# A change to a kernel

A Trainium2 kernel in Tile. Each change is traced through the code before it is run; then its result is given, and at the end why.

## The inputs

From the reference program:

~~~python
D_MODEL = 1024
BATCH = 1
SEQ = 1024
DEPTH = 1
DEC_BATCH = 8
DEC_SEQ = 8
PAST_LEN = 512
PAGE_SIZE = 128
HEAD_DIM = 64
RW_DIM = D_MODEL // 4
RW_HEADS = RW_DIM // HEAD_DIM
W_LORA = 64
A_LORA = 64
G_LORA = 128
RW_PROJ = 3 * RW_DIM + W_LORA + A_LORA + G_LORA
CONV_DIM = D_MODEL // 4
CONV_GROUPS = CONV_DIM // HEAD_DIM
CONV_K = 3
SB_DIM = D_MODEL // 2
SB_HEADS = SB_DIM // HEAD_DIM
SB_BIAS_INIT = -8.0
MIX_DIM = RW_DIM + CONV_DIM + SB_DIM
IN_COLS = RW_PROJ + 3 * CONV_DIM + 3 * SB_DIM
D_FF = 4 * D_MODEL
PLE_DIM = 256
Q_BLOCK = 128
RMS_EPS = 1e-6
GN_EPS = 64e-5
kernel_name = 'hybrid_rwkv7_shortconv_stickbreak_step'
~~~

The reference program's inputs, by name, type and shape:

~~~text
x_prompt: float32 [1, 1024, 1024]
x_sample: float32 [8, 8, 1024]
cache_k: float32 [1, 40, 128, 8, 64]
cache_v: float32 [1, 40, 128, 8, 64]
state_wkv: float32 [1, 8, 4, 64, 64]
state_shift: float32 [1, 8, 1024]
state_conv: float32 [1, 8, 2, 256]
page_table: int32 [8, 4]
p_prompt: float32 [1, 1, 1024, 256]
p_sample: float32 [1, 8, 8, 256]
g_mix: float32 [1, 1024]
w_in: float32 [1, 1024, 3328]
mu_shift: float32 [1, 1024]
w0: float32 [1, 256]
w2: float32 [1, 64, 256]
a0: float32 [1, 256]
a2: float32 [1, 64, 256]
g2: float32 [1, 128, 256]
k_k: float32 [1, 256]
k_a: float32 [1, 256]
r_k: float32 [1, 4, 64]
gn_w: float32 [1, 256]
gn_b: float32 [1, 256]
conv_w: float32 [1, 3, 256]
q_gain: float32 [1, 64]
k_gain: float32 [1, 64]
sb_bias: float32 [1, 8]
w_out: float32 [1, 1024, 1024]
g_mlp: float32 [1, 1024]
w_up: float32 [1, 1024, 4096]
w_down: float32 [1, 4096, 1024]
g_ple: float32 [1, 1024]
w_ple_gate: float32 [1, 1024, 1024]
w_ple_proj: float32 [1, 256, 1024]
~~~

## The kernel

This version passes the check below. Parts that the changes do not touch are left out, as marked.

~~~python
import itertools
import math
from contextlib import ExitStack
import concourse.bass as bass
import concourse.tile as tile
from concourse import mybir
from concourse._compat import with_exitstack
from concourse.masks import make_identity
import concourse._compat as _compat
def _warn_once_fixed(msg, *args, **kwargs):
    kwargs.pop("level", None)
_compat.warn_once_per_call_stack = _warn_once_fixed
_compat.log.warn_once_per_call_stack = _warn_once_fixed
bass.log.warn_once_per_call_stack = _warn_once_fixed
F32 = mybir.dt.float32
F32R = mybir.dt.float32r
I32 = mybir.dt.int32
AF = mybir.ActivationFunctionType
ALU = mybir.AluOpType
AX = mybir.AxisListType
PSUM = bass.MemoryType.PSUM
DRAM = bass.MemoryType.DRAM
D = 1024
NP = 1024
NB = 8
NJ = 8
NS = NB * NJ
T = NP + NS
CH = ((0, 384), (384, 384), (768, 320))
C0 = math.exp(-0.5)
RMS_EPS = 1e-6
GN_EPS = 64e-5
PAGES = 4
NA = 15
AA = 2
CA = (5, 4)
AB_ = 2
@with_exitstack
def hybrid_step(ctx: ExitStack, tc: tile.TileContext, I, O):
    nc = tc.nc
    V, S, G, PE, SP = nc.vector, nc.scalar, nc.gpsimd, nc.tensor, nc.sync
    (y_prompt, y_sample, k_prompt, v_prompt, wkv_prompt, shift_prompt, conv_prompt,
     k_sample, v_sample, wkv_sample, shift_sample, conv_sample) = O
    def f(t):
        return t.bitcast(F32)
    def split(dst_hi, dst_lo, src):
        S.copy(dst_hi, src)
        V.tensor_sub(dst_lo, src, f(dst_hi))
    consts = ctx.enter_context(tc.tile_pool(name="consts", bufs=1))
    dram = ctx.enter_context(tc.tile_pool(name="dram", bufs=1, space=DRAM))
    psum = ctx.enter_context(tc.tile_pool(name="psum", bufs=1, space=PSUM))
    def banks(*ids):
        turn = itertools.cycle(ids)
        def take():
            i = next(turn)
            return psum.tile([128, 512], F32, name=f"b{i}", bufs=1)
        return take
# ... lines 58 to 63 left out
    def bigs(pool, name):
        return [pool.tile([128, 4, T], F32R, name=f"{name}{g}", tag="big", bufs=4) for g in range(2)]
    ar_s = dram.tile([3, 2, 128, T], F32, name="ar_s")
    bk_s = dram.tile([2, 2, 128, T], F32, name="bk_s")
    bon_s = dram.tile([2, 128, T], F32, name="bon_s")
    g_s = dram.tile([2, 128, T], F32, name="g_s")
    stk_s = dram.tile([2, 8, 2, 64, NP], F32, name="stk_s")
    v_s = dram.tile([8, 8, 128, 128], F32, name="v_s")
    new_s = [dram.tile([NS, 512], F32, name=f"new{n}") for n in range(3)]
    l_s = dram.tile([16, 4, 64, 64], F32, name="l_s"), dram.tile([1, 4, 64, 64], F32, name="l_s1")
    t_s = dram.tile([2, 16, 4, 2, 32, 32], F32, name="t_s"), dram.tile([4, 1, 4, 2, 16, 16], F32, name="t_s1")
    mix_s = dram.tile([8, 128, T], F32, name="mix_s")
    xp_in = I["x_prompt"][0]
    xs_in = I["x_sample"].rearrange("b j d -> (b j) d")
    hpool = tc.alloc_tile_pool(name="hT", bufs=1)
    hT = bigs(hpool, "h_hi"), bigs(hpool, "h_lo")
    wpool = tc.alloc_tile_pool(name="w_in", bufs=1, reuse_waits="tile")
    rp = tc.alloc_tile_pool(name="rw", bufs=1, reuse_waits="tile")
    km = tc.alloc_tile_pool(name="wkv_masks", bufs=1, side="right", reuse_waits="tile")
    xpool = tc.alloc_tile_pool(name="x", bufs=1, side="right", reuse_waits="tile")
    def x_tile(i):
        r = 128 if i < 8 else NS
        xt = xpool.tile([128, D], F32, name="xt", bufs=4)
        SP.dma_start(xt[:r], xp_in[i * 128:i * 128 + 128, :] if i < 8 else xs_in)
        return xt, r
    xts = [x_tile(0)]
    gbc = xpool.tile([128, D], F32, name="gbc")
# ... lines 91 to 93 left out
    ident = consts.tile([128, 128], F32)
    make_identity(nc, ident)
    ident_r = consts.tile([128, 128], F32R)
    G.tensor_copy(ident_r, ident)
    bones = consts.tile([128, 128], F32)
# ... lines 99 to 101 left out
    onesq = consts.tile([128, 128], F32)
    G.memset(onesq, 1.0)
    eps_rms = consts.tile([128, 1], F32)
    G.memset(eps_rms, RMS_EPS)
    eps_kk = consts.tile([128, 1], F32)
    G.memset(eps_kk, 1e-12)
    eps_gn = consts.tile([128, 1], F32)
    G.memset(eps_gn, GN_EPS)
    def P1(name, i=0):
        return par[:, col[name] + i:col[name] + i + 1]
    pcs = consts.tile([128, 2, 24], F32)
    class Weights:
        def __init__(self, pool):
            self.pool = pool
        def load(self, src, nk=8, ncol=256, tag="w", sub=None):
            wh = self.pool.tile([128, nk * ncol], F32R, name="wh", tag=tag + "h", bufs=2)
            wl = self.pool.tile([128, nk * ncol], F32R, name="wl", tag=tag + "l", bufs=2)
            wh3, wl3 = (w[:, :nk * ncol].rearrange("p (k c) -> p k c", k=nk) for w in (wh, wl))
            step = max(1, 1024 // ncol)
            for k0 in range(0, nk, step):
                n = min(step, nk - k0)
                raw = self.pool.tile([128, 1024], F32, name="wr", bufs=2)
# ... lines 124 to 129 left out
    def gemm_t(ps, w, m, x, t0, n, nk=8):
        wh, wl = w
        xh, xl = x
        c = slice(m * 128, m * 128 + 128)
        for k in range(nk):
            a, b = xh[k // 4][:, k % 4, t0:t0 + n], xl[k // 4][:, k % 4, t0:t0 + n]
            PE.matmul(ps[:, :n], wh[:, k, c], a, start=(k == 0), stop=False)
            PE.matmul(ps[:, :n], wh[:, k, c], b, start=False, stop=False)
            PE.matmul(ps[:, :n], wl[:, k, c], a, start=False, stop=(k == nk - 1))
    w_in = I["w_in"][0]
    W = Weights(wpool)
    def w_cols(c0):
        return W.load(w_in[:, c0:c0 + 256])
    S.activation(pcs[:, 0, 0:1], eps_rms, AF.Sqrt)
    for i in range(9):
# ... lines 145 to 149 left out
        st = xpool.tile([128, 2], F32, name="st", bufs=5)
        h = xpool.tile([128, D], F32, name="h", bufs=3)
        S.activation(h[:r], xt[:r], AF.Square, accum_out=st[:r, 0:1])
        S.activation(st[:r, 1:2], st[:r, 0:1], AF.Sqrt, bias=eps_rms[:r], scale=1.0 / D)
        rs = xpool.tile([128, 1], F32, name="rs", bufs=5)
# ... lines 155 to 168 left out
    prow = consts.tile([nrows, 128], F32)
# ... lines 170 to 176 left out
    par = consts.tile([128, nrows], F32)
# ... lines 178 to 180 left out
    om = consts.tile([128, 10], F32)
    V.tensor_scalar(om[:, 0:8], par[:, col["mu_shift"]:col["mu_shift"] + 8], -1.0, 1.0, op0=ALU.mult, op1=ALU.add)
    V.tensor_scalar(om[:, 8:10], par[:, col["k_a"]:col["k_a"] + 2], -1.0, 1.0, op0=ALU.mult, op1=ALU.add)
    mfull = km.tile([128, 2, 2, 64], F32, name="mfull")
# ... lines 185 to 198 left out
    lvl = km.tile([128, 64], F32, name="lvl")
# ... lines 200 to 202 left out
    id128 = km.tile([128, 64], F32, name="id128")
    for s in range(2):
        G.tensor_copy(id128[64 * s:64 * s + 64, :], ident[64 * s:64 * s + 64, 64 * s:64 * s + 64])
    bp = tc.alloc_tile_pool(name="wkv_base", bufs=1, side="right", reuse_waits="tile")
    def wkv_products(j, am, bm):
        for c0 in (0, 8, 16):
# ... lines 209 to 215 left out
            LT = bp.tile([128, 8, 64], F32, name="LT", bufs=2)
# ... lines 217 to 221 left out
    def wkv_base(pool, nc_, BS, l_s, t_s, tags=("Z", "X", "Q"), bufs=(1, 1, 1)):
        na = 64 // BS
        np_ = nc_ * 4
        P_ = slice(0, na * np_)
        Z = pool.tile([128, BS, BS], F32, name="base_Z", tag=tags[0], bufs=bufs[0])
        X = pool.tile([128, 2, BS, BS], F32, name="base_X", tag=tags[1], bufs=bufs[1])
        Q = pool.tile([128, BS * BS // 4], F32, name="base_Q", tag=tags[2], bufs=bufs[2])
# ... lines 229 to 242 left out
    LW = NP + 2 + NB * (NJ + 2)
    def pe_tile(name, dtype=F32):
        return rp.tile([128, LW], dtype, name=name, tag="pe", bufs=12)
# ... lines 246 to 253 left out
    shT = rp.tile([128, 8, NB], F32, name="shT")
# ... lines 255 to 260 left out
    reset = rp.tile([128, T], F32, name="reset")
# ... lines 262 to 264 left out
    last = rp.tile([9, 1024], F32, name="last")
# ... lines 266 to 288 left out
    def lora(dst, i, j, prods, func, bias):
        c = slice(j * 128, j * 128 + 128)
        for t0, n in CH:
            ps = tr()
            for k, (lhs, p, rhs) in enumerate(prods):
                PE.matmul(ps[:, :n], lhs[p, i, c], rhs[p, t0:t0 + n], start=k == 0, stop=k == len(prods) - 1)
            if func is None:
                S.copy(dst[:, t0:t0 + n], ps[:, :n])
            else:
                S.activation(dst[:, t0:t0 + n], ps[:, :n], func, bias=bias)
# ... lines 299 to 318 left out
    for j in range(2):
# ... lines 320 to 327 left out
        rk = rp.tile([128, 9, 2], F32, name="rk", bufs=2)
# ... lines 329 to 331 left out
        for a in range(2):
            rb = pe_tile("rb", F32R)
            rbs.append((rb, rp.tile([128, 2, 64], F32R, name=f"rb8{a}")))
# ... lines 335 to 388 left out
    sbp = tc.alloc_tile_pool(name="sb", bufs=1, reuse_waits="tile")
    def hp(h):
        return slice(64 * (h % 2), 64 * (h % 2) + 64)
    def h4(t, n=256):
        return t[:, :n].rearrange("p (h c) -> p h c", h=4)
    def j2(t, n=128):
        return t[:, :n].rearrange("p (j c) -> p j c", j=2)
    def wkv_local(cs, res, local, sample=False):
        ne = len(cs)
        E = range(ne)
        P_ = slice(0, 64 * ne)
        def es(e):
            return slice(64 * e, 64 * e + 64)
        def ks(e):
            return slice(64 - 64 * e, 128 - 64 * e)
        ar = kp.tile([128, ne, 2, 3, 64], F32, name="ar", bufs=1 if sample else 3)
        bk = kp.tile([128, ne, 2, 2, 64], F32, name="bk", bufs=1 if sample else 3)
        TT = kp.tile([128, 4, 2, 64], F32, name="TT", bufs=1 if sample else 3)
# ... lines 407 to 416 left out
        BS = 16 if sample else 32
# ... lines 418 to 421 left out
        def R(e, p=slice(0, 128)):
            return ar[p, e, :, 2 * e, :]
        AB = kp.tile([128, ne, 4, 192], F32, name="AB", bufs=1 if sample else 3)
# ... lines 425 to 437 left out
        pn = local()
# ... lines 439 to 443 left out
        UV = kp.tile([128, ne, 4, 64], F32, name="UV", bufs=1 if sample else 3)
        pn = local()
# ... lines 446 to 456 left out
        X = kp.tile([128, 4, 64], F32, name="X", bufs=1 if sample else 2)
        S.copy(X[P_], h4(px)[P_])
        if not sample:
            LM = kp.tile([128, 4, 64], F32, name="LM", bufs=1 if sample else 2)
# ... lines 461 to 467 left out
            Y1 = kp.tile([128, 4, 64], F32, name="Y1", bufs=1 if sample else 2)
# ... lines 469 to 487 left out
        Wm = kp.tile([128, 4, 64], F32, name="Wm", bufs=1 if sample else 2)
        V.tensor_copy(Wm[P_], p4[P_, :, 64:128])
        yield
        Rm = kp.tile([128, ne, 2, 64], F32, name="Rm", bufs=1 if sample else 3)
        FT = kp.tile([128, ne, 2, 64], F32, name="FT", bufs=1 if sample else 3)
# ... lines 493 to 503 left out
    def wkv_out(c0, n, Yg, chain):
        N = 2 * n
        t_ = slice(c0, c0 + n)
        gt = kp.tile([128, 2, n], F32, name="gt", bufs=1)
        SP.dma_start(gt[:, :, :n], g_s[:, :, t_].rearrange("j p t -> p j t"))
        bt = kp.tile([128, 2, n], F32, name="bt", bufs=1)
# ... lines 510 to 512 left out
        yc = kp.tile([128, 2, n], F32, name="yc", bufs=2)
# ... lines 514 to 516 left out
        sq = kp.tile([128, 2, n], F32, name="sqy", bufs=1)
# ... lines 518 to 521 left out
        S.activation(sv, j2(pv, N), AF.Sqrt, bias=eps_gn, scale=1.0 / 64)
# ... lines 523 to 531 left out
    def wkv_chain(c, AB, UV, Wm, Rm, FT):
        py = ybank()
# ... lines 534 to 539 left out
        PG = kp.tile([128, 2, 2, 64], F32, name="PG", bufs=2)
        V.tensor_mul(PG, g4, pcs[:, :, c:c + 2].rearrange("p j e -> p e j")[:, :, :, None].to_broadcast([128, 2, 2, 64]))
        yield
        for e in range(2):
# ... lines 544 to 556 left out
            Sn = kp.tile([128, 2, 64], F32, name="St", bufs=3)
# ... lines 558 to 562 left out
        Yg = kp.tile([128, 2, 128], F32, name="Yg", bufs=2)
# ... lines 564 to 566 left out
    def run(*gens):
        gens = list(gens)
        while gens:
            for g in list(gens):
                if next(g, gens) is gens:
                    gens.remove(g)
    def wkv_prompt_chunks():
        ready = {}
        def locals_(pairs, bank, wait):
            for _ in range(wait):
                yield
            for c in pairs:
                res = []
                yield from wkv_local((c, c + 1), res, bank)
                ready[c] = res
        def chains():
            for c in range(0, 16, 2):
                while c not in ready:
                    yield
                yield from wkv_chain(c, *ready.pop(c))
# ... lines 587 to 593 left out
        ot = kp.tile([128, 2, 64], F32, name="St", bufs=3)
# ... lines 595 to 597 left out
    def wkv_sample_chunk(bank):
        sp = kp
        wkv_base(kp, 1, 16, l_s[1], t_s[1], ("um", "GS", "um"), (2, 1, 2))
        bm = sp.tile([128, NB, 64], F32, name="bm")
# ... lines 602 to 609 left out
        S0 = sp.tile([128, 2, NB, 64], F32, name="S0")
        for j in range(2):
            pt = bank()
            s_in = sp.tile([128, NB, 64], F32, name="s_in", tag="um", bufs=2)
# ... lines 614 to 623 left out
        Yg = kp.tile([128, 2, 64], F32, name="Yg")
        py = bank()
# ... lines 626 to 635 left out
        for j in range(2):
            pg, pf = bank(), bank()
            ums = []
            for h in (2 * j, 2 * j + 1):
                um = sp.tile([128, NB, 64], F32, name="um", tag="um", bufs=2)
# ... lines 641 to 644 left out
            for h in (2 * j, 2 * j + 1):
                bmk = sp.tile([64, NB, 64], F32, name="bmk", bufs=1)
                V.tensor_mul(bmk, AB[0:64, 0, h, None, 0:64].to_broadcast([64, NB, 64]), bm[0:64])
                PE.matmul(pf[hp(h), :], Wm[0:64, h, :], bmk.rearrange("p b k -> p (b k)"), start=True, stop=True)
            FT = sp.tile([128, NB, 64], F32, name="FTs", tag="um", bufs=2)
            V.tensor_add(FT, pf.rearrange("p (b k) -> p b k", b=NB), id128[:, None, :].to_broadcast([128, NB, 64]))
            GS = sp.tile([128, NB, 64], F32, name="GS", bufs=1)
# ... lines 652 to 664 left out
            so = sp.tile([128, NB, 64], F32, name="so", tag="um", bufs=2)
# ... lines 666 to 669 left out
    kp = tc.alloc_tile_pool(name="wkv", bufs=1, side="right", reuse_waits="tile")
    wkv_prompt_chunks()
    kp.release()
    kp = tc.alloc_tile_pool(name="wkv_s", bufs=1, side="right", reuse_waits="tile")
    ap = tc.alloc_tile_pool(name="att_a", bufs=1, side="right", reuse_waits="tile")
    SB0 = 1792
    gains = sbp.tile([128, 2, 64], F32, name="gains")
    gainT = sbp.tile([128, 2], F32, name="gainT")
# ... lines 678 to 686 left out
    def project(hf, n, w, i0):
# ... lines 688 to 697 left out
        nat = sbp.tile([128, 2, 256], F32, name="nat", bufs=5)
# ... lines 699 to 702 left out
        if n < 2:
            sq = sbp.tile([128, 512], F32, name="sq", bufs=1)
            S.square(sq[:, :256 * ni], ps)
            ss = sbp.tile([128, 8], F32, name="ss", bufs=3)
# ... lines 707 to 711 left out
    def keep(hf, n, i0, nat):
# ... lines 713 to 715 left out
        if n == 1 or n == 0 and i0 == 8:
            out = sbp.tile([128, 2, 256], F32, name="kg", bufs=2)
# ... lines 718 to 727 left out
        if n == 2 and i0 < 8:
            for i in range(2):
                src = nat[:, i].rearrange("p (h d) -> p h d", h=4)
                spl = sbp.tile([128, 4, 128], F32R, name="spl", tag="st", bufs=4)
# ... lines 732 to 734 left out
    def stack(hf, n, i0, nat):
# ... lines 736 to 741 left out
        S.activation(raw, pt, AF.Copy, scale=gainT[:, n:n + 1])
        hl = [sbp.tile([128, 512], F32R, name=f"st{e}", tag="st", bufs=4) for e in "hl"]
# ... lines 744 to 765 left out
    def attention(ap, q0, q1, zbank, wbank, obank, AHEAD):
        bias = ap.tile([128, 2, 8], F32, name="bias")
# ... lines 768 to 771 left out
        def prep(h):
            stk = []
            for name, n, r0 in (("k", 1, 0), ("q", 0, 256 * q0), ("x", 0, 256 * q0)):
                r = slice(r0, 256 * q1)
                o = ap.tile([128, 256 * q1 - r0], F32R, name=f"stk_{name}", bufs=2)
# ... lines 777 to 782 left out
            vs = ap.tile([128, 2 * q1, 128], F32R, name="vs", bufs=2)
# ... lines 784 to 786 left out
        def weights(h, qb):
            kk, qa, qx, _ = heads[h]
            for i in (2 * qb, 2 * qb + 1):
                L = 128 * (i + 1)
                q = slice(i * 128 - 256 * q0, i * 128 + 128 - 256 * q0)
                beta = ap.tile([128, 256 * q1], F32, name="beta", bufs=2 * AHEAD + 2)
                keep = ap.tile([128, 256 * q1 + 1], F32, name="keep", bufs=3 if q0 else 2)
                G.memset(keep[:, L:L + 1], 1.0)
                for c0 in range(0, L, 512):
                    n = min(512, L - c0)
                    pz = zbank()
                    PE.matmul(pz[:, :n], qa[:, q], kk[:, c0:c0 + n], start=True, stop=False)
                    PE.matmul(pz[:, :n], qx[:, q], kk[:, c0:c0 + n], start=False, stop=True)
                    S.activation(beta[:, c0:c0 + n], pz[:, :n], AF.Sigmoid, bias=bias[:, 0, h:h + 1])
                    S.activation(keep[:, c0:c0 + n], pz[:, :n], AF.Sigmoid, bias=bias[:, 1, h:h + 1], scale=-1.0)
                for t, fill in ((keep, 1.0), (beta, 0.0)):
                    own = t[:, L - 128:L]
                    G.affine_select(own, own, pattern=[[-1, 128]], compare_op=ALU.is_ge, fill=fill, base=-1,
                                    channel_multiplier=1)
                V.tensor_tensor_scan(keep[:, 0:L][:, ::-1], keep[:, 0:L][:, ::-1], onesq[:, 0:1].to_broadcast([128, L]),
                                     1.0, op0=ALU.mult, op1=ALU.mult)
                (G if i % 2 and q0 else V).tensor_mul(beta[:, 0:L], beta[:, 0:L], keep[:, 1:L + 1])
                wts[h, i] = beta
        def values(h, qb):
# ... lines 811 to 815 left out
            for g in range(qb + 1):
                pw = wbank()
                wh = ap.tile([128, 2, 256], F32R, name="wth", bufs=2)
                wl = ap.tile([128, 2, 256], F32R, name="wtl", bufs=2)
# ... lines 820 to 831 left out
                for e in range(2):
                    kt = 2 * g + e
                    c = slice(128 if kt == last_kt else 0, 256)
                    PE.matmul(po[:, c], vs[:, kt, :], wh[:, e, c], start=kt == 0, stop=False)
                    PE.matmul(po[:, c], vs[:, kt, :], wl[:, e, c], start=False, stop=kt == last_kt)
            o32 = ap.tile([128, 256], F32, name="o32", bufs=2)
            S.copy(o32[d], po[64 - 64 * s:128 - 64 * s, 0:256])
# ... lines 839 to 850 left out
    cv = tc.alloc_tile_pool(name="cv", bufs=1, reuse_waits="tile")
    gemm_cv = banks(0, 1)
    def convolution():
        cst = cv.tile([16, 256], F32, name="cst")
# ... lines 855 to 858 left out
        for j in range(2):
            t = cv.tile([128, LW], F32, name="cc", bufs=2)
# ... lines 861 to 867 left out
        for j in range(2):
            u = cv.tile([128, LW], F32, name="ue", bufs=2)
# ... lines 870 to 887 left out
            cl = cv.tile([9, 2, 128], F32, name="cl", bufs=2)
# ... lines 889 to 891 left out
            y = cc[j]
            S.activation(y[:, 0:LW - 2], u[:, 2:LW], AF.Copy, scale=P1("conv_w", 4 + j))
            V.scalar_tensor_tensor(y[:, 0:LW - 2], u[:, 1:LW - 1], P1("conv_w", 2 + j), y[:, 0:LW - 2],
                                   op0=ALU.mult, op1=ALU.add)
            V.scalar_tensor_tensor(y[:, 0:LW - 2], u[:, 0:LW - 2], P1("conv_w", j), y[:, 0:LW - 2],
                                   op0=ALU.mult, op1=ALU.add)
        w = W.load(w_in[:, CV0:CV0 + 256])
        for j in range(2):
# ... lines 900 to 911 left out
            SP.dma_start(mix_s[2 + j][:, NP:T], ue[j][:, 0:NS])
    wkv_sample_chunk(banks(2))
    conv, att = convolution(), attention(ap, 0, 2, banks(3, 4), banks(5, 6), banks(7), AA)
    run(*[conv] * CA[0], *[att] * CA[1])
    cv.release()
    wpool.release()
    hpool.release()
    wpool = tc.alloc_tile_pool(name="w_mlp", bufs=1, reuse_waits="tile")
    xpa = tc.alloc_tile_pool(name="x_a", bufs=1, reuse_waits="tile")
    hpa = tc.alloc_tile_pool(name="h_a", bufs=1, reuse_waits="tile")
    wka = tc.alloc_tile_pool(name="work_a", bufs=1, reuse_waits="tile")
    class Pieces:
        def __init__(self, nk):
            self.kp = min(nk, 4)
            self.cp = 512 // self.kp
            self.hl = {}
        def __call__(self, e, k, m):
            c = 128 * m
            t = self.hl[k // self.kp, c // self.cp][e].rearrange("p (k c) -> p k c", k=self.kp)
            return t[:, k % self.kp, c % self.cp:c % self.cp + 128]
    def raw_weights(src, k0, kp, c0, nc_, raw=None):
        if raw is None:
            raw = wpool.tile([128, 1024], F32, name="wr", bufs=2)
        r3 = raw[:, :kp * nc_].rearrange("p (k c) -> p k c", k=kp)
        SP.dma_start(r3, src[k0 * 128:(k0 + kp) * 128, c0:c0 + nc_].rearrange("(k p) c -> p k c", p=128))
        return r3
    def split_piece(src, sub=None, pool=None, tag="w", bufs=10):
        hl = [(pool or wpool).tile([128, 512], F32R, name=f"{tag}{e}", bufs=bufs) for e in "hl"]
        h3, l3 = (t.rearrange("p (k c) -> p k c", k=src.shape[1]) for t in hl)
        S.copy(h3, src)
        (sub or G).tensor_sub(l3, src, f(h3))
        return hl
    def load(src, nk, ncol, sub=None):
        w = Pieces(nk)
        kp, cp = w.kp, w.cp
        for c0 in range(0, ncol, 2 * cp):
            n = min(2 * cp, ncol - c0)
            for k0 in range(0, nk, kp):
                r3 = raw_weights(src, k0, kp, c0, n)
                for c in range(0, n, cp):
                    w.hl[k0 // kp, (c0 + c) // cp] = split_piece(r3[:, :, c:c + cp], sub)
        return w
    def gemm_p(ps, w, m, x, t0, n, nk=8):
        xh, xl = x
        for k in range(nk):
            a, b = xh[k // 4][:, k % 4, t0:t0 + n], xl[k // 4][:, k % 4, t0:t0 + n]
            PE.matmul(ps[:, :n], w(0, k, m), a, start=(k == 0), stop=False)
            PE.matmul(ps[:, :n], w(0, k, m), b, start=False, stop=False)
            PE.matmul(ps[:, :n], w(1, k, m), a, start=False, stop=(k == nk - 1))
    W_ = PAGES * 128 + NS
    krows = I["cache_k"][0].rearrange("p s h d -> (p s) (h d)")
    vrows = I["cache_v"][0].rearrange("p s h d -> (p s) (h d)")
    fetched = [None]
    def page_rows(pool):
        idx = pool.tile([128, 32], I32, name="idx")
        pti = pool.tile([128, 32], I32, name="pti")
        src = I["page_table"]
        SP.dma_start(pti, bass.AP(tensor=src.tensor, offset=src.offset, ap=[[0, 128], [1, 32]]))
        io = pool.tile([128, 32], I32, name="io")
        G.iota(io, pattern=[[0, 32]], base=0, channel_multiplier=1)
        V.tensor_scalar(idx, pti, 128, None, op0=ALU.mult)
        V.tensor_add(idx, idx, io)
        def page(pool, name, rows_, b, n, bufs):
            t = pool.tile([128, 512], F32, name=name, bufs=bufs)
            fetched[0] = G.indirect_dma_start(
                out=t, out_offset=None, in_=rows_,
                in_offset=bass.IndirectOffsetOnAxis(ap=idx[:, b * PAGES + n:b * PAGES + n + 1], axis=0))
            return t
        return page
    def row_constants(pool):
        qi = pool.tile([128, 1], I32, name="qi")
        G.iota(qi, pattern=[[0, 1]], base=0, channel_multiplier=1)
        def bits(mask, scale):
            i = pool.tile([128, 1], I32, name="qm_i", bufs=2)
            V.tensor_scalar(i, qi, mask, None, op0=ALU.bitwise_and)
            t = pool.tile([128, 1], F32, name=f"bits{mask}")
            V.tensor_copy(t, i)
            if scale != 1.0:
                V.tensor_scalar(t, t, scale, None, op0=ALU.mult)
            return t
        qm, lo, pick, rq = bits(7, 1.0), bits(16, 0.5), bits(24, 0.125), bits(103, 1.0)
        pair, head = bits(96, 0.0625), bits(8, 0.125)
        hi = pool.tile([128, 1], F32, name="hi")
        V.tensor_add(hi, lo, qm)
        V.tensor_add(head, head, pair)
        kj = pool.tile([128, 4, 8], F32, name="kj")
        G.iota(kj, pattern=[[32, 4], [1, 8]], base=0, channel_multiplier=0, allow_small_or_imprecise_dtypes=True)
        ej = pool.tile([128, 16], F32, name="ej")
        G.iota(ej, pattern=[[1, 16]], base=0, channel_multiplier=0, allow_small_or_imprecise_dtypes=True)
        before = pool.tile([128, 2, 16], F32, name="before")
        V.tensor_scalar(before[:, 0], ej, lo, None, op0=ALU.is_ge)
        V.tensor_scalar(before[:, 1], ej, hi, None, op0=ALU.is_lt)
        V.tensor_mul(before[:, 0], before[:, 0], before[:, 1])
        neg = pool.tile([128, 4, NS], F32, name="neg")
        G.memset(neg, -1.0e30)
        for bp in range(4):
            V.tensor_scalar(neg[:, bp, 16 * bp:16 * bp + 16], before[:, 0], 1.0e30, -1.0e30, op0=ALU.mult, op1=ALU.add)
        own = pool.tile([128, 4], F32, name="own")
        V.tensor_scalar(own, ej[:, 0:4], pick, None, op0=ALU.is_equal)
        same = pool.tile([128, 32], F32, name="same")
        V.tensor_scalar(same, kj.rearrange("p r q -> p (r q)"), rq, None, op0=ALU.is_equal)
        db = pool.tile([128, 2], F32, name="db")
        biases = pool.tile([128, 2, 8], F32, name="biases")
# ... lines 1015 to 1018 left out
        V.reduce_sum(db[:, 0:1], biases[:, 0], axis=AX.X)
        V.tensor_scalar(db[:, 1:2], db[:, 0:1], -1.0, None, op0=ALU.mult)
        return db, neg, own, same
    def decode():
        nat = []
        for n in range(3):
            t = dp.tile([64, 4, 128], F32, name=f"d{n}")
# ... lines 1026 to 1028 left out
        Qb = dp.tile([128, 4, NB, 32], F32, name="Qb")
        G.memset(Qb, 0.0)
        kT = dp.tile([128, 4, NS], F32, name="kT")
# ... lines 1032 to 1042 left out
        def scores(ps, bp, keys):
            for e in range(2):
                for r in range(4):
                    PE.matmul(ps[32 * r:32 * r + 32, :], Qb[:, r, 2 * bp + e, :], keys[e][:, r, :], start=e == 0,
                              stop=e == 1)
# ... lines 1048 to 1051 left out
        o32 = dp.tile([128, 4, NS], F32, name="do32")
        for bp in range(4):
            kts = []
            for s in range(2):
                b = 2 * bp + s
                KT = dp.tile([128, 4, 512], F32, name="KT", bufs=3)
# ... lines 1058 to 1066 left out
            beta = dp.tile([128, W_], F32, name="dbeta", bufs=2)
            keep = dp.tile([128, W_ + 1], F32, name="dkeep", bufs=2)
            G.memset(keep[:, W_:W_ + 1], 1.0)
            for src_, c, n in ((pz, 0, 512), (neg[:, bp, :], 512, NS)):
                S.activation(beta[:, c:c + n], src_, AF.Sigmoid, bias=db[:, 0:1])
                S.activation(keep[:, c:c + n], src_, AF.Sigmoid, bias=db[:, 1:2], scale=-1.0)
            V.tensor_tensor_scan(keep[:, 0:W_][:, ::-1], keep[:, 0:W_][:, ::-1], onesq[:, 0:1].to_broadcast([128, W_]),
                                 1.0, op0=ALU.mult, op1=ALU.mult)
            V.tensor_mul(beta, beta, keep[:, 1:W_ + 1])
            wT = dp.tile([128, 5, 128], F32, name="wT", bufs=2)
# ... lines 1077 to 1096 left out
            ow = dp.tile([128, 4, 64], F32, name="ow", bufs=2)
# ... lines 1098 to 1105 left out
    class Part:
        def __init__(self, xpool, pool, hpool, t0, n, chunks):
            self.pool, self.hpool, self.t0, self.n, self.chunks = pool, hpool, t0, n, chunks
            self.x = xpool.tile([128, 8, n], F32, name="x")
            self.ntmp, self.nbig = 4, n
            self.tiles = range(t0 // 128, -(-(t0 + n) // 128))
        def big(self, name):
            return [[self.hpool.tile([128, 4, self.nbig], F32R, name=f"{name}{e}{g}", tag="big", bufs=4)[:, :, :self.n]
                     for g in range(2)] for e in "hl"]
        def act(self, name, dtype):
            return self.pool.tile([128, 2, self.n], dtype, name=name, tag="act", bufs=4)
        def tmp(self, name):
            return self.pool.tile([128, 512], F32, name=name, tag="tmp", bufs=self.ntmp)
        def load_mix(self, ms):
            t0, n = self.t0, self.n
            if ms[0] == 0:
                self.h = self.big("m")
            for m in ms:
                t = self.act("mixl", F32)[:, 0, :]
                SP.dma_start(t, mix_s[m][:, t0:t0 + n])
                hi, lo = (self.h[e][m // 4][:, m % 4, :] for e in range(2))
                S.copy(hi, t)
                V.tensor_sub(lo, t, f(hi))
        def load_x(self, bank):
            t0 = self.t0
            for i in self.tiles:
                r = 128 if i < 8 else NS
                for g in range(2):
                    xt = self.tmp("xr")
                    c = slice(g * 512, g * 512 + 512)
                    SP.dma_start(xt[:r], xp_in[i * 128:i * 128 + 128, c] if i < 8 else xs_in[:, c])
                    pt = bank().rearrange("p (k t) -> p k t", k=4)
                    for k in range(4):
                        PE.transpose(pt[:, k, :r], xt[:r, k * 128:k * 128 + 128], ident[:r, :r])
                    S.copy(self.x[:, 4 * g:4 * g + 4, i * 128 - t0:i * 128 - t0 + r], pt[:, :, :r])
        def norm(self, gain, bank, wide=False, pool=False):
            self.h = self.big("n")
            for m in range(8):
                hi, lo = (self.h[e][m // 4][:, m % 4, :] for e in range(2))
                if pool:
                    t = self.tmp("xg")[:, :self.n]
                    S.activation(t, self.x[:, m], AF.Copy, scale=P1(gain, m))
                    S.copy(hi, t)
                    G.tensor_sub(lo, t, f(hi))
                    continue
                S.activation(hi, self.x[:, m], AF.Copy, scale=P1(gain, m))
                V.scalar_tensor_tensor(lo, self.x[:, m], P1(gain, m), f(hi), op0=ALU.mult, op1=ALU.subtract)
            self.rms(bank, wide)
        def rms(self, bank, wide=False):
            sums, sq = self.act("sums", F32), [self.act("sq", F32) for _ in range(2)]
            for m in range(8):
                t = sums[:, m] if m < 2 else sq[m // 2 % 2][:, m % 2]
                S.square(t, self.x[:, m])
                if m >= 2:
                    (G, V)[m % 2].tensor_add(sums[:, m % 2], sums[:, m % 2], t)
            V.tensor_add(sums[:, 0], sums[:, 0], sums[:, 1])
            self.rb = self.pool.tile([128, self.n], F32, name="rb", bufs=1)
            if not wide:
                n, ni = self.n, len(self.tiles)
                ps = bank()
                for i in range(ni):
                    e = min(n, 128 * i + 128)
                    PE.matmul(ps[:, i:i + 1], sums[:, 0, e - 128:e], onesq[:, 0:1], start=True, stop=True)
                rs = self.pool.tile([128, ni], F32, name="rs", bufs=2)
                S.activation(rs, ps[:, :ni], AF.Sqrt, bias=eps_rms, scale=1.0 / D)
                V.reciprocal(rs, rs)
                for t0 in range(0, n, 512):
                    r = min(512, n - t0)
                    ps = bank()
                    for i in range(t0 // 128, -(-(t0 + r) // 128)):
                        c = min(128, n - 128 * i)
                        PE.matmul(ps[:, 128 * i - t0:128 * i - t0 + c], rs[:, i:i + 1].to_broadcast([128, 128]),
                                  ident[:, 128 - c:], start=True, stop=True)
                    S.copy(self.rb[:, t0:t0 + r], ps[:, :r])
            else:
                for t0, n in self.chunks:
                    ps = bank()
                    PE.matmul(ps[:, :n], onesq, sums[:, 0, t0:t0 + n], start=True, stop=True)
                    S.activation(self.rb[:, t0:t0 + n], ps[:, :n], AF.Sqrt, bias=eps_rms, scale=1.0 / D)
                    V.reciprocal(self.rb[:, t0:t0 + n], self.rb[:, t0:t0 + n])
        def operands(self, gain, ids, pool, bufs, direct=False):
            n = self.n // 2
            out = {}
            for i in ids:
                t = pool.tile([128, 4, 2 * n], F32R, name=f"op{i}", tag="big", bufs=bufs)
                out[i] = t.rearrange("p k t -> p (k t)").rearrange("p (e k t) -> p e k t", e=2, k=4)
            need = set(ids)
            for k in range(4):
                if direct:
                    for i in ids:
                        m, t = {11: (k, slice(0, n)), 21: (4 + k, slice(0, n)), 22: (4 + k, slice(n, 2 * n))}[i]
                        hi = out[i][:, 0, k]
                        S.activation(hi, self.x[:, m, t], AF.Copy, scale=P1(gain, m))
                        V.scalar_tensor_tensor(out[i][:, 1, k], self.x[:, m, t], P1(gain, m), f(hi), op0=ALU.mult,
                                               op1=ALU.subtract)
                    continue
                h = self.act("hk", F32)
                for e in range(2):
                    S.activation(h[:, e], self.x[:, 4 * e + k], AF.Copy, scale=P1(gain, 4 * e + k))
                t = self.act("tk", F32)
                val = {11: h[:, 0, :n], 21: h[:, 1, :n], 22: h[:, 1, n:], 1: t[:, 0, :n], 2: t[:, 0, n:],
                       3: t[:, 1, :n], 4: t[:, 1, n:]}
                if need & {1, 2, 4}:
                    V.tensor_sub(val[1], h[:, 0, n:], val[11])
                if need & {2, 4}:
                    V.tensor_sub(val[2], val[22], val[1])
                if 4 in need:
                    V.tensor_sub(val[4], val[21], val[2])
                if 3 in need:
                    V.tensor_sub(val[3], val[22], h[:, 0, n:])
                for a, i in enumerate(ids):
                    S.copy(out[i][:, 0, k], val[i])
                    (V, G)[(a + k) % 2].tensor_sub(out[i][:, 1, k], val[i], f(out[i][:, 0, k]))
            return out
    w_up, w_down = I["w_up"][0], I["w_down"][0]
    def out_proj(p, k0=0, nk=8, bank=acc, order=None):
        nm = 16 // nk
        x = [h[k0 // 4:] for h in p.h]
        for m0 in order or range(0, 8, nm):
            w = load(w_out[k0 * 128:(k0 + nk) * 128, m0 * 128:(m0 + nm) * 128], nk, nm * 128)
            for m in range(m0, m0 + nm):
                for t0, n in p.chunks:
                    ps = bank()
                    gemm_p(ps, w, m - m0, x, t0, n, nk=nk)
                    V.tensor_add(p.x[:, m, t0:t0 + n], ps[:, :n], p.x[:, m, t0:t0 + n])
    def up(p, fb):
        w = load(w_up[:, fb * 256:fb * 256 + 256], 8, 256)
        ah, al = p.act("ah", F32R), p.act("al", F32R)
        for m in range(2):
            for t0, n in p.chunks:
                ps = acc()
                gemm_p(ps, w, m, p.h, t0, n)
                r = p.tmp("r")
                V.scalar_tensor_tensor(r[:, :n], ps[:, :n], 0.0, p.rb[:, t0:t0 + n], op0=ALU.max, op1=ALU.mult)
                S.square(r[:, :n], r[:, :n])
                S.copy(ah[:, m, t0:t0 + n], r[:, :n])
# ... lines 1242 to 1244 left out
    def block_sums(src, c0, s_, raw=(None, None)):
        r = [raw_weights(src, 4 * k, 4, c0, 256, raw[k]) for k in range(2)]
        a = {(m, k): r[k][:, :, 128 * m:128 * m + 128] for m in range(2) for k in range(2)}
        s_ = [t.rearrange("p (k c) -> p k c", k=4) for t in s_]
        V.tensor_add(s_[0], a[1, 0], a[1, 1])
        V.tensor_sub(s_[1], s_[0], a[0, 0])
        V.tensor_sub(s_[2], a[0, 0], a[1, 0])
        V.tensor_sub(s_[3], a[0, 1], s_[1])
        return {2: s_[1], 3: s_[2], 1: s_[0], 11: a[0, 0], 12: a[0, 1], 4: s_[3], 22: a[1, 1]}
    def seven(w, ops, n, bank, held, add, out, behind=(), order=None):
        behind = iter(behind)
        def product(i, j):
            o = bank()[:, :n]
            wh, wl = (t.rearrange("p (k c) -> p k c", k=4) for t in w[i])
            x = ops[j]
            for k in range(4):
                PE.matmul(o, wh[:, k], x[:, 0, k], start=k == 0, stop=False)
                PE.matmul(o, wh[:, k], x[:, 1, k], start=False, stop=False)
                PE.matmul(o, wl[:, k], x[:, 0, k], start=False, stop=k == 3)
            next(behind, None)
            return o
        def first():
            p1 = held("p1")
            S.copy(p1, product(11, 11))
            return p1
        if order == "11 first":
            p1 = first()
            u2 = add("u2", product(2, 2), p1)
            u3 = add("u3", product(3, 3), u2)
            q5, q4 = product(1, 1), None
        else:
            q6, q7, q5 = product(2, 2), product(3, 3), product(1, 1)
            q4 = product(22, 4) if order == "22 early" else None
            p1 = first()
            u2 = add("u2", q6, p1)
            u3 = add("u3", q7, u2)
        v = add("v", q5, u2)
        out(1, 1, add("c", q5, u3))
        if q4 is not None:
            out(1, 0, add("c", q4, u3))
        out(0, 0, add("c", product(12, 21), p1))
        out(0, 1, add("c", product(4, 22), v))
        if q4 is None:
            out(1, 0, add("c", product(22, 4), u3))
    def up7(p, fb, ops, pool):
        t = block_sums(w_up, fb * 256, [pool.tile([128, 512], F32, name=f"s{i}") for i in range(4)])
# ... lines 1291 to 1294 left out
        def out(m, e, c):
            t = slice(e * n, e * n + n)
            V.scalar_tensor_tensor(c, c, 0.0, p.rb[:, t], op0=ALU.max, op1=ALU.mult)
            S.square(c, c)
            ends[:] = [S.copy(ah[:, m, t], c), G.tensor_sub(al[:, m, t], c, f(ah[:, m, t]))]
        def held(name):
            return pool.tile([128, n], F32, name=name)
        def add(name, c, t):
            r = p.tmp("c")[:, :n] if name == "c" else held(name)
            V.tensor_add(r, c, t)
            return r
        seven(w, ops, n, up_bank, held, add, out)
        last_up[:] = ends
        return p, fb, ah, al
    def down(p, fb, ah, al, bank=acc, sub=V):
        w = load(w_down[fb * 256:fb * 256 + 256, :], 2, 1024, sub=sub)
        for m in range(8):
            for t0, n in p.chunks:
                ps = bank()
                gemm_p(ps, w, m, ([ah], [al]), t0, n, nk=2)
                V.tensor_add(p.x[:, m, t0:t0 + n], ps[:, :n], p.x[:, m, t0:t0 + n])
    w_out = I["w_out"][0]
    A = Part(xpa, wka, hpa, 0, 512, ((0, 512),))
# ... lines 1318 to 1324 left out
    pre = tc.alloc_tile_pool(name="pages", bufs=1, side="right", reuse_waits="tile")
# ... lines 1326 to 1328 left out
    ap = tc.alloc_tile_pool(name="att_b", bufs=1, side="right", reuse_waits="tile")
    run(attention(ap, 2, 4, banks(3, 4), banks(5, 6), banks(7), AB_))
    ap.release()
    dp = tc.alloc_tile_pool(name="dec", bufs=1, side="right", reuse_waits="tile")
# ... lines 1333 to 1335 left out
    mpb = tc.alloc_tile_pool(name="mlp_b", bufs=1, side="right", reuse_waits="tile")
    B = Part(mpb, mpb, mpb, 512, 576, ((0, 288), (288, 288)))
    B.load_mix(range(8))
    B.load_x(tr)
    out_proj(A, 4, 4)
    A.norm("g_mlp", acc, wide=True)
    u = up(A, 0)
    for fb in range(1, NA - 1):
        u, before = up(A, fb), u
        down(*before)
    out_proj(B, order=(0, 4, 2, 6))
    u, before = up(A, NA - 1), u
    down(*before)
    B.rms(banks(6, 7))
    ops = B.operands("g_mlp", (2, 3, 1, 4), mpb, 4)
    before, u = u, up(A, NA)
# ... lines 1352 to 1355 left out
    hpb = tc.alloc_tile_pool(name="h_b", bufs=1, reuse_waits="tile")
    ops.update(B.operands("g_mlp", (11, 21, 22), hpb, 3))
    up_bank, down_bank = banks(0, 1, 2, 3, 4), banks(5, 6, 7)
    u = up7(B, 0, ops, hpb)
    for fb in range(1, 16):
        u, before = up7(B, fb, ops, hpb), u
        down(*before, bank=down_bank)
    hpb.release()
    A.pool = A.hpool = wka = tc.alloc_tile_pool(name="ple_a", bufs=1, reuse_waits="tile")
    A.ntmp, A.nbig = 2, B.n
# ... lines 1366 to 1369 left out
    def ple_inputs(p):
        p.p = [[p.act(f"p{e}", F32R)] for e in "hl"]
        for i in p.tiles:
            r = 128 if i < 8 else NS
            t = p.tmp("pn")[:, :256]
            SP.dma_start(t[:r], pp_in[i * 128:i * 128 + 128, :] if i < 8 else ps_in)
            pt = out_tr()
            for k in range(2):
                PE.transpose(pt[:, k * 128:k * 128 + r], t[:r, k * 128:k * 128 + 128], ident[:r, :r])
            p3 = pt[:, :256].rearrange("p (k t) -> p k t", k=2)[:, :, :r]
            dst = slice(i * 128 - p.t0, i * 128 - p.t0 + r)
            S.copy(p.p[0][0][:, :, dst], p3)
            V.tensor_sub(p.p[1][0][:, :, dst], p3, f(p.p[0][0][:, :, dst]))
    def gated(p, w2_, m2, m, t0, n, gate):
        pp = pproj()
        gemm_p(pp, w2_, m2, p.p, t0, n, nk=2)
        g = p.tmp("g")[:, :n]
        V.tensor_mul(g, gate, p.rb[:, t0:t0 + n])
        S.activation(g, g, AF.Sigmoid)
        V.tensor_mul(g, pp[:, :n], g)
        V.tensor_add(p.x[:, m, t0:t0 + n], p.x[:, m, t0:t0 + n], g)
    def store(p, m):
        c = slice(m * 128, m * 128 + 128)
        pt = out_tr() if p is A else out_b()
        yt = p.tmp("yt").rearrange("p (i c) -> p i c", c=128)
        for i in range(4):
            PE.transpose(pt[:, i * 128:i * 128 + 128], p.x[:, m, i * 128:i * 128 + 128], ident)
        S.copy(yt, pt.rearrange("p (i c) -> p i c", c=128))
        SP.dma_start(yp[p.t0:p.t0 + 512, c].rearrange("(i p) c -> p i c", p=128), yt)
        if p is B:
            pt = pproj()
            PE.transpose(pt[:NS, :128], p.x[:, m, 512:576], ident)
            yt = p.tmp("yt")
            S.copy(yt[:NS, :128], pt[:NS, :128])
            SP.dma_start(ys[:, c], yt[:NS, :128])
    def gate(p, sl):
        w = load(wg_[:, sl * 256:sl * 256 + 256], 8, 256)
        w2_ = load(wp_[:, sl * 256:sl * 256 + 256], 2, 256)
        for m2 in range(2):
            for t0, n in p.chunks:
                ps = acc()
                gemm_p(ps, w, m2, p.h, t0, n)
                gated(p, w2_, m2, 2 * sl + m2, t0, n, ps[:, :n])
            store(p, 2 * sl + m2)
    gate_bank = banks(5, 7, 0, 1, 2)
    def gate7_weights(sl, w):
        s_ = [A.act("s", F32) for _ in range(2)]
        raw = [None] * 2 if sl % 2 == 0 else [B.act("wr", F32).rearrange("p a t -> p (a t)")[:, :1024] for _ in range(2)]
        t = block_sums(wg_, sl * 256, [s_[i // 2][:, i % 2] for i in range(4)], raw)
        rp = raw_weights(wp_, 0, 2, sl * 256, 256, A.tmp("wr"))
        for n, i in enumerate((11, 2, 3, 1, 12, 4, 22) if sl else (2, 3, 1, 22, 11, 12, 4)):
            w[i] = split_piece(t[i], (G, V)[n % 2])
            if n == 6:
                w["p"] = Pieces(2)
                w["p"].hl[0, 0] = split_piece(rp, V)
            yield
    def gate7(p, sl, ops, w, behind):
# ... lines 1427 to 1429 left out
        def held(name):
            i = names.index(name)
            return u[i // 2][:, i % 2, :n]
        def add(name, c, t):
            r = p.tmp("c")[:, :n] if name == "c" else held(name)
            V.tensor_add(r, c, t)
            return r
        def out(m2, e, c):
            gated(p, w["p"], m2, 2 * sl + m2, e * n, n, c)
            done.append(m2)
            if done.count(m2) == 2:
                store(p, 2 * sl + m2)
        seven(w, ops, n, gate_bank, held, add, out, behind, "11 first" if sl else "22 early")
    down(*u, bank=down_bank)
    with tc.issue_after(last_up[0].ins), tc.issue_after(last_up[1].ins):
        A.norm("g_ple", banks(0, 1), pool=True)
    ple_inputs(A)
    gate(A, 0)
    ops = B.operands("g_ple", (2, 3, 1, 4), mpb, 4)
    B.rms(banks(3, 4))
    gate(A, 1)
    ple_inputs(B)
    gate(A, 2)
    gate(A, 3)
    ops.update(B.operands("g_ple", (11, 21, 22), wka, 4, direct=True))
    w = {}
    for _ in gate7_weights(0, w):
        pass
    for sl in range(4):
        after = {}
# ... lines 1460 to 1465 left out
_INS = ["x_prompt", "x_sample", "cache_k", "cache_v", "state_wkv", "state_shift", "state_conv", "page_table",
        "p_prompt", "p_sample", "g_mix", "w_in", "mu_shift", "w0", "w2", "a0", "a2", "g2", "k_k", "k_a", "r_k",
        "gn_w", "gn_b", "conv_w", "q_gain", "k_gain", "sb_bias", "w_out", "g_mlp", "w_up", "w_down", "g_ple",
        "w_ple_gate", "w_ple_proj"]
_OUTS = [(1, 1024, 1024), (8, 8, 1024), (1, 1, 1024, 8, 64), (1, 1, 1024, 8, 64), (1, 1, 4, 64, 64), (1, 1, 1024),
         (1, 1, 2, 256), (1, 8, 8, 8, 64), (1, 8, 8, 8, 64), (1, 8, 4, 64, 64), (1, 8, 1024), (1, 8, 2, 256)]
def kernel(**inputs):
    import numpy as np
    import concourse.bacc as bacc
    from concourse.bass_utils import run_bass_kernel_spmd
    nc = bacc.Bacc("TRN2", target_bir_lowering=False, num_devices=1)
    arrays, ins = {}, {}
    for name in _INS:
        a = np.ascontiguousarray(inputs[name])
        arrays[f"in_{name}"] = a
        ins[name] = nc.dram_tensor(f"in_{name}", a.shape, mybir.dt.from_np(a.dtype), kind="ExternalInput").ap()
    outs = [nc.dram_tensor(f"out_{i}", s, F32, kind="ExternalOutput").ap() for i, s in enumerate(_OUTS)]
# ... lines 1483 to 1487 left out
~~~

## The check

Each version is built for the chip and then run in the instruction-level simulator with its race detector on. The run must end, and the outputs must be finite and agree with the reference within bounds. A version can fail by a data race, a semaphore race, a deadlock, NaN or inf, wrong values, a read of memory that it has not written, or a refusal by the build. The simulator fills memory that was never written with NaN and refuses most reads of bytes that still belong to an earlier tile. Tile gives a tile its slot at its first write; tiles of one tag take their slots in the order in which the code first writes them, while other ready work may be reordered; a deadlock over slots is found when the kernel is built. The race detector takes semaphore waits and drains, with what follows from them, as order. Queue order serves between TensorE's matmuls and transposes, except in the row-tile case below; on another engine it does not order a compute instruction's write after an earlier compute instruction's read, whatever the distance. It also counts as data races, when nothing orders them, two engines on one PSUM bank and 32-partition quadrant, reads included; two matmuls from different row tiles of one tiling mode into one bank and quadrant; and two Pool instructions in which different Q7 cores both read or both write the same 16 partitions, the cores being counted from each operand's start partition. A wait on an engine's compute instruction covers its earlier compute instructions. Most reads of SBUF or PSUM bytes last written under another tensor's name are refused, padding included.

## Change 1, to the kernel above

~~~diff
--- before.py
+++ after.py
@@ -1142,14 +1142,8 @@
             self.h = self.big("n")
             for m in range(8):
                 hi, lo = (self.h[e][m // 4][:, m % 4, :] for e in range(2))
-                if pool:
-                    t = self.tmp("xg")[:, :self.n]
-                    S.activation(t, self.x[:, m], AF.Copy, scale=P1(gain, m))
-                    S.copy(hi, t)
-                    G.tensor_sub(lo, t, f(hi))
-                    continue
                 S.activation(hi, self.x[:, m], AF.Copy, scale=P1(gain, m))
-                V.scalar_tensor_tensor(lo, self.x[:, m], P1(gain, m), f(hi), op0=ALU.mult, op1=ALU.subtract)
+                (G if pool else V).scalar_tensor_tensor(lo, self.x[:, m], P1(gain, m), f(hi), op0=ALU.mult, op1=ALU.subtract)
             self.rms(bank, wide)
         def rms(self, bank, wide=False):
             sums, sq = self.act("sums", F32), [self.act("sq", F32) for _ in range(2)]
@@ -1444,11 +1438,11 @@
     with tc.issue_after(last_up[0].ins), tc.issue_after(last_up[1].ins):
         A.norm("g_ple", banks(0, 1), pool=True)
     ple_inputs(A)
+    ple_inputs(B)
     gate(A, 0)
     ops = B.operands("g_ple", (2, 3, 1, 4), mpb, 4)
     B.rms(banks(3, 4))
     gate(A, 1)
-    ple_inputs(B)
     gate(A, 2)
     gate(A, 3)
     ops.update(B.operands("g_ple", (11, 21, 22), wka, 4, direct=True))
~~~

### Trace

1. Hunk list, in diff order.
 - `norm`: the `pool=True` branch goes, and with it `tmp("xg")` (tag "tmp"), its `S.copy` and `G.tensor_sub`. `hi` now comes straight from `S.activation`, and `lo` from `scalar_tensor_tensor` on G. Inputs are `self.x[:, m]`, `P1(gain, m)`, `f(hi)`; all are SBUF.
 - Tail: `ple_inputs(B)` moves from after `gate(A, 1)` to before `gate(A, 0)`. It therefore precedes `B.operands(...)` and `B.rms(banks(3, 4))`. It touches tags "act" and "tmp" of B's pool and the bank of `out_tr()`.

2. Does the new G instruction read or write something unsafe? `x` is [128, 8, n] F32, `par` is a consts tile, and `hi` and `lo` are slices of the "big" tiles. No operand is in PSUM, so the ban on Pool in PSUM is not touched. All start at partition 0. The value is x*gain - hi, the same residue as t - hi. `par` is already read by `P1` in S.activation. Tile puts a wait from ScalarE's `hi` to G. The Trainium skill does not say whether Pool carries out the scalar-tensor-tensor form with a pointer scalar, so a refusal stays possible but unproved here.

3. What waits leave with the removed block? Only those through `xg`: activation to copy, activation to G, and the release of 8 "tmp" tiles of A, where `A.ntmp = 2`. Fewer tiles in that tag cannot starve it. `issue_after` still wraps all the calls, and `last_up` is unchanged.

4. `ple_inputs(B)`: `p.p = [[p.act(f"p{e}", F32R)] for e in "hl"]` makes two tiles of tag "act", `bufs=4`, in `mpb`, since `B = Part(mpb, mpb, mpb, 512, 576, ...)`. Only A's pools are reassigned in the printed lines. First writes are `S.copy(p.p[0][0]...)` and `V.tensor_sub(p.p[1][0]...)` at tile i=4; B's tiles are 4..8, the last with r=64. Before that, the last `up7` result `ah, al` holds two slots until `down(*u, bank=down_bank)` has read them. That down depends on nothing later, so those slots come free.

5. When are the two p tiles released? Their readers are `gemm_p(pp, w2_, m2, p.p, t0, n, nk=2)` in `gated(B, ...)`, called from gate7's `out` for sl 0..3, two m2, two e: 16 calls. After each, `V.tensor_mul(g, gate, p.rb[...])` needs `rb`, and `V.tensor_mul(g, pp[:, :n], g)` frees the `pproj` bank. With eight PSUM banks in all, 16 products cannot all be finished before `rb` exists. Both p tiles thus stay held until after `B.rms`, at any reordering.

6. `B.operands("g_ple", (2, 3, 1, 4), mpb, 4)` with two slots left: k=0 takes `hk` and `tk`. At k=1 `hk` needs a slot; the first `hk` is released once k=0's subtractions that read it finish. Nothing there waits on a later tile. The same holds through k=3, so this piece completes with 2 held + 2 rotating = 4.

7. `B.rms`: `sums, sq = self.act("sums", F32), [self.act("sq", F32) for _ in range(2)]`, same tag, same pool. Run by hand:
 - m=0, 1 write `sums` (slot 3 of 4).
 - m=2, 3 write `sq[1]`, because m // 2 % 2 = 1 (slot 4).
 - m=4 writes `sq[0]`, first write, needing a fifth slot: p hi, p lo, `sums`, `sq[1]` hold all four.
 
 Can one be given back? `sq[1]` has accessors at m=6 and 7. The add at m=6 updates `sums[:, 0]`, which must follow the m=4 add, which reads `sq[0]`. `sums` is read by the closing add and the matmuls. The p tiles wait on `rb`, made from `sums`. Each path returns to the slot wanted by `sq[0]`, a cycle.

8. Cross-check on the earlier order: `B.rms` ran with 3 tiles and no p tiles, then `ple_inputs(B)` took 2, and gate7_weights at odd sl takes 2 `wr`, giving 4. That fits bufs=4 exactly, so the count of the older version is consistent. Lines of gate7 are left out; they do not affect the order of the rms.

9. A's side: `A.norm` with its rms precedes `ple_inputs(A)`, so A's "act" never needs p plus sums plus both sq. B's "tmp" has ntmp 4 and `pn` tiles are released after their transposes. No trouble there.

10. Weighing: the slot cycle at m=4 of `B.rms` exists on every schedule and is found when Tile builds the kernel. The Pool instruction form is an unsupported suspicion that would give a refusal. The forecast is a deadlock over the "act" slots.

Verdict before the run: it deadlocks (chance of passing: 4 in 100).

### Result

The version was refused by the build.

~~~text
ValueError: I-18119: Engine Pool is invalid for TensorScalarPtr instruction. Must be DVE. A scalar_tensor_tensor runs only on the Vector engine (DVE), and the compiler refuses the program. Use nc.vector.scalar_tensor_tensor
  line 1478, in kernel: hybrid_step(tc, ins, outs)
  line 1439, in hybrid_step: A.norm("g_ple", banks(0, 1), pool=True)
  line 1146, in norm: (G if pool else V).scalar_tensor_tensor(lo, self.x[:, m], P1(gain, m), f(hi), op0=ALU.mult, op1=ALU.subtract)
~~~

## Trying a fix

The build refuses `scalar_tensor_tensor` on engine Pool: that form runs only on the Vector engine. Step 2 left this open. Message line 1146 is the residue line; `pool=True` at line 1439 makes `(G if pool else V)` choose G, which the first hunk introduced. The removed branch gave Pool a plain `tensor_sub`. No other printed `scalar_tensor_tensor` goes to G. The repair has to issue the fused form from V, which needs no `xg`; keeping Pool would need a scaled temporary again. Behind the refusal stands step 7's cycle: two p tiles, `sums` and two `sq` want five slots of B's "act", which has four. So `ple_inputs(B)` has to follow `B.rms`; it can still precede `gate(A, 1)`, whereas a fifth buffer would cost space.

~~~diff
--- before.py
+++ after.py
@@ -1144,5 +1144,5 @@
                 hi, lo = (self.h[e][m // 4][:, m % 4, :] for e in range(2))
                 S.activation(hi, self.x[:, m], AF.Copy, scale=P1(gain, m))
-                (G if pool else V).scalar_tensor_tensor(lo, self.x[:, m], P1(gain, m), f(hi), op0=ALU.mult, op1=ALU.subtract)
+                V.scalar_tensor_tensor(lo, self.x[:, m], P1(gain, m), f(hi), op0=ALU.mult, op1=ALU.subtract)
             self.rms(bank, wide)
         def rms(self, bank, wide=False):
@@ -1439,8 +1439,8 @@
         A.norm("g_ple", banks(0, 1), pool=True)
     ple_inputs(A)
-    ple_inputs(B)
     gate(A, 0)
     ops = B.operands("g_ple", (2, 3, 1, 4), mpb, 4)
     B.rms(banks(3, 4))
+    ple_inputs(B)
     gate(A, 1)
     gate(A, 2)
~~~

The residue uses the same Vector form as `A.norm("g_mlp", ...)`, so the refusal ends. In `B.rms` three "act" tiles fit in four slots; they are released before the two p tiles need more, and two p plus two odd-`sl` `wr` tiles make four later. No pool grows. The p transposes come one gate earlier than before the change, in banks from a left-out line, where whole-bank tiles keep the waits. The remaining risk is an unseen slot interaction, judged small. Chance of passing: 91 in 100.

The patched version passed the check.

The run confirms that the refusal ends with the residue on V, though the patched version was not run on a chip. The patch cures the fault for the check. It keeps `xg` out but gives up Pool for the residue and most of the advance of `ple_inputs(B)`. Moving `B.rms` ahead of it might keep more. No run tested the second hunk alone, so the slot cycle is recounted, not shown.

## Why change 1 failed

The deciding rule comes from the message: a `scalar_tensor_tensor` is accepted on the Vector engine alone. Operand memory, shapes, slots and values play no part in the refusal. Before the change the removed branch served the `pool=True` call: ScalarE formed the scaled value and rounded it, and Pool was left with a plain two-tensor subtraction.

On a chip. The build refuses this version, so no program exists and nothing reaches a chip.

The trace in hindsight. Step 2 had the right line. It went through the operands' memory, start partition and value, found the instruction form open, and left it as "a refusal stays possible but unproved here". The printed code held evidence for more: every printed `scalar_tensor_tensor` before the change is issued on `V`, while `G` gets `tensor_sub`, `tensor_mul` and `tensor_add`.

Step 10 then ranked a slot cycle first without comparing times. The engine of a `scalar_tensor_tensor` is checked as its line is traced; slots are given out later, when the whole kernel is scheduled. A refusal at `A.norm` therefore comes before any deadlock.

The cycle of steps 4 to 7 recounts correctly, but no run reached it. The patched version does not have it, since `ple_inputs(B)` again follows `B.rms(banks(3, 4))`.

To carry over. When a change moves a scalar_tensor_tensor to Pool, check that the engine accepts that instruction form before studying slots or order; the message here allows it only on the Vector engine, and such a refusal is met before scheduling.
